# A change to a kernel

A Trainium2 kernel in Tile. Each change is traced through the code before it is run; then its result is given, and at the end why.

## The inputs

From the reference program:

~~~python
D_MODEL = 1024
BATCH = 1
SEQ = 1024
DEPTH = 2
N_MIXERS = 3
CHUNK = 128
NORM_EPS = 1e-6
OUT_SCALE = 0.5
SSD_EXPAND = 2
SSD_DI = SSD_EXPAND * D_MODEL
SSD_HEADDIM = 64
SSD_HEADS = SSD_DI // SSD_HEADDIM
SSD_GROUPS = 8
SSD_STATE = 128
SSD_CONV = 4
SSD_CONV_DIM = SSD_DI + 2 * SSD_GROUPS * SSD_STATE
SSD_IN = SSD_DI + SSD_CONV_DIM + SSD_HEADS
DT_MIN = 0.001
DT_MAX = 0.1
RET_HEADS = 4
RET_DK = D_MODEL // RET_HEADS
RET_DV = 2 * RET_DK
RET_DVTOT = RET_HEADS * RET_DV
RET_THETA = 10000.0
RET_IN = 2 * RET_HEADS * RET_DK + 2 * RET_DVTOT
DSA_HEADS = 16
DSA_HEADDIM = 64
DSA_KV_HEADS = 4
DSA_GQA = DSA_HEADS // DSA_KV_HEADS
DSA_WIDTH = DSA_HEADS * DSA_HEADDIM
IDX_HEADS = 16
IDX_DIM = 64
TOPK_MAX = 256
Q_BLOCK = 128
ROPE_THETA = 500000.0
ROPE_FRACTION = 4
DSA_SPLITS = (DSA_WIDTH, DSA_KV_HEADS * DSA_HEADDIM, DSA_KV_HEADS * DSA_HEADDIM,
              DSA_WIDTH, IDX_HEADS * IDX_DIM, IDX_DIM, IDX_HEADS)
DSA_IN = sum(DSA_SPLITS)
def setup_inputs(seed: int = 0) -> dict:
    key = jax.random.key(seed)
    kx, k0, k1, k2, k3, kf = jax.random.split(key, 6)
    inputs = {
        "x": jax.random.normal(kx, (BATCH, SEQ, D_MODEL), jnp.float32),
        "positions": jnp.broadcast_to(jnp.arange(SEQ, dtype=jnp.int32), (BATCH, SEQ)),
    }
    inputs.update(_ssd_params(k0, "l0_"))
    inputs.update(_ret_params(k1, "l1_"))
    inputs.update(_dsa_params(k2, "l2_"))
    inputs.update(_ssd_params(k3, "l3_"))
    inputs["final_norm"] = _gain(kf, D_MODEL)
    return inputs
def setup_inputs(seed=0):
    import zlib
    import numpy as np
    out = dict(_drawn_inputs(seed))
    spreads = {}
    factors = {'l0_norm': 3.88,
     'l0_conv_b': 3.863,
     'l0_d_skip': 8.0,
     'l0_gnorm': 5.79,
     'l1_norm': 5.175,
     'l1_gnorm': 8.0,
     'final_norm': 2.702}
    for name, (base, spread) in spreads.items():
        noise = np.random.default_rng([zlib.crc32(name.encode()), seed]).standard_normal(out[name].shape)
        drawn = base * np.exp(spread * noise) if base else spread * noise
        out[name] = __import__('jax').numpy.asarray(drawn.astype(out[name].dtype))
    for name, factor in factors.items():
        out[name] = (out[name] * factor).astype(out[name].dtype)
    return out
~~~

## The kernel

This version passes the check below. Parts that the changes do not touch are left out, as marked.

~~~python
import math
from contextlib import ExitStack
from fractions import Fraction
import numpy as np
import concourse.bacc as bacc
import concourse.bass as bass
import concourse.tile as tile
from concourse import mybir
from concourse.bass_utils import run_bass_kernel_spmd
F32 = mybir.dt.float32
F32R = mybir.dt.float32r
I32 = mybir.dt.int32
# ... lines 13 to 16 left out
P = 128
T = 1024
D = 1024
KT = D // P
NC = T // P
HALF = 512
EPS = 1e-6
SSD_G = 8
SSD_H = 32
SSD_HD = 64
RH = 4
DV = 512
MAGIC = 12582912.0
RSQRT_SEED = float(0x5F3759DF)
VO = dict(n0=0, gn0=8, n1=24, gn1=32, fn=48, dsk=56, cw=72, dtb=232, alog=233)
NV = 265
CO = dict(ident=0, ones=128, tri=256, rowq=384, rowk=416, inv=448)
NCONST = 449
# ... lines 35 to 39 left out
    for _ in range(count):
# ... lines 41 to 52 left out
def merge(*seqs):
    gens = [[iter(g), n, 0] for g, n in seqs]
    while gens:
        gens.sort(key=lambda e: (e[2] + 0.5) / e[1])
        e = gens[0]
        try:
            next(e[0])
            e[2] += 1
        except StopIteration:
            gens.pop(0)
def take(gen, n):
    for _ in range(n):
# ... lines 65 to 70 stand in the diff
def split(nc, hi, lo, src):
    nc.scalar.copy(hi, src)
    nc.vector.tensor_tensor(lo, src, hi.bitcast(F32), ALU.subtract)
class WStream:
    def __init__(self, nc, cx, srcs, ahead, name, pools=None):
        self.nc, self.cx, self.srcs, self.ahead, self.name = nc, cx, srcs, ahead, name
        self.pools = pools or [(cx.gp, 2)]
        self.ring = [pl for pl, n in self.pools for _ in range(n)]
        self.ready, self.next = [], 0
    def prep(self):
        i = self.next
# ... lines 82 to 88 stand in the diff
        hi = pool.tile([P, 1024], F32R, tag="whi", bufs=n, name=f"{self.name}h{i}")
        lo = pool.tile([P, 1024], F32R, tag="wlo", bufs=n, name=f"{self.name}l{i}")
        split(nc, hi, lo, raw)
        self.ready.append((hi, lo))
        self.next += 1
    def get(self):
        while len(self.ready) < 1 + self.ahead and self.next < len(self.srcs):
# ... lines 96 to 101 left out
class Layer0:
    def __init__(self, tc, cx):
        self.tc, self.cx, nc = tc, cx, tc.nc
        self.nc = nc
        con = cx.con
        self.es = ExitStack()
        self.ps = self.es.enter_context(tc.tile_pool(name="ps0", bufs=1, space=PSUM))
        self.sb = self.es.enter_context(tc.tile_pool(name="sb0", bufs=1, side="right"))
        self.ident = con[:, CO["ident"] : CO["ident"] + P]
        self.ones = con[:, CO["ones"] : CO["ones"] + P]
        self.tri = con[:, CO["tri"] : CO["tri"] + P]
        idx = {"dt": 48}
        for g in range(SSD_G):
            for j in range(2):
                idx[("z", g, j)] = 2 * g + j
                idx[("x", g, j)] = 16 + 2 * g + j
            idx[("B", g)] = 32 + g
            idx[("C", g)] = 40 + g
        self.steps = [["dt", ("B", 0), ("C", 0), ("x", 0, 0), ("x", 0, 1)]]
        for g in range(SSD_G):
            nxt = [("B", g + 1), ("C", g + 1), ("x", g + 1, 0), ("x", g + 1, 1)] if g + 1 < SSD_G else []
            self.steps.append(nxt + [("z", g, 0), ("z", g, 1)])
# ... lines 124 to 160 stand in the diff
        for k in range(KT):
            ks = slice(k * P, (k + 1) * P)
            mm3(self.nc, pt, w[0][:, ks], w[1][:, ks], self.hh[k][:, sl], self.hl[k][:, sl], k == 0, k == KT - 1)
        return pt
# ... lines 165 to 178 stand in the diff
        pt = cx.mm_tile("dtt")
        for c in range(NC):
            nc.tensor.transpose(
                pt[:, c * SSD_H : (c + 1) * SSD_H], self.dtT[:, c * P : (c + 1) * P], ident[:SSD_H, :SSD_H]
# ... lines 183 to 189 stand in the diff
        nc.scalar.activation(e, e, AF.Exp, scale=-1.0)
        nc.vector.tensor_scalar(u, e, 1.0, None, ALU.add)
        nc.scalar.activation(l, u, AF.Ln)
        nc.vector.tensor_scalar(a, u, -1.0, None, ALU.add)
        nc.vector.tensor_tensor(e, e, a, ALU.subtract)
        nc.vector.reciprocal(u, u)
        nc.vector.tensor_tensor(e, e, u, ALU.mult)
        nc.vector.tensor_tensor(l, l, e, ALU.add)
# ... lines 198 to 207 left out
        pw = cx.mm_tile("ptot")
        nc.tensor.matmul(pw[:, :W], self.ones, a, start=True, stop=True)
        self.acum, self.cdb, self.wde, self.dth = small("acum"), small("cdb"), small("wde"), small("dth")
        nc.vector.tensor_copy(self.acum, pc[:, :W])
        nc.scalar.activation(self.cdb, pw[:, :W], AF.Exp)
        nc.vector.tensor_tensor(e, pw[:, :W], self.acum, ALU.subtract)
        nc.scalar.activation(e, e, AF.Exp)
        nc.vector.tensor_scalar(self.dth, dt, 0.5, None, ALU.mult)
# ... lines 216 to 222 stand in the diff
        acd = cx.dram.tile([NC * SSD_H, P], F32, name="acd")
        for i in range(2):
            nc.sync.dma_start(acd[i * P : (i + 1) * P, :], acT[:, i * P : (i + 1) * P])
        self.acd = (acd.tensor, acd.offset)
        self.dsk2 = self.tile([P, 16], "dsk2", 1, "dsk2")
        nc.vector.tensor_scalar(self.dsk2, vec[:, VO["dsk"] : VO["dsk"] + 16], 0.5, None, ALU.mult)
        self.mask4 = self.tile([P, P], "mask4", 1, "mask4")
        nc.vector.tensor_scalar(self.mask4, self.tri, 0.25, None, ALU.mult)
        yield
    def conv_unit(self, s):
        nc, cx = self.nc, self.cx
# ... lines 234 to 255 stand in the diff
        nc = self.nc
        g, j = s[1:]
        ws = self.ws.get()
        w = self.tile([P, T], "w", 2, f"w{g}_{j}")
        for h in range(2):
# ... lines 261 to 268 stand in the diff
        for s in lst:
            if s == "dt":
                yield from self.dt_unit()
            elif s[0] == "z":
                yield from self.z_unit(s)
            else:
                yield from self.conv_unit(s)
    def load_decay(self, g, q):
        nc, st = self.nc, self.S[g]
# ... lines 278 to 280 left out
        acb = self.tile([P, 4, 4, P], "acb", 2, f"acb{g}_{q}")
# ... lines 282 to 289 left out
        for h in range(4):
            j, hh = divmod(h, 2)
# ... lines 292 to 300 left out
    def front(self, g, c):
        nc, st, ident = self.nc, self.S[g], self.ident
        BT, CT, X = st[("B",)], st[("C",)], [st[("x", 0)], st[("x", 1)]]
# ... lines 304 to 311 left out
        col = c * SSD_H + g * 4
# ... lines 313 to 315 left out
        nc.vector.tensor_tensor(hv(xdt), hv(pa[:, :256]), bc(self.dth), ALU.mult)
        xde = bn = None
        if c < NC - 1:
            xde = self.tile([P, 256], "xde", 2, f"xde{g}_{c}")
            nc.vector.tensor_tensor(hv(xde), hv(pa[:, :256]), bc(self.wde), ALU.mult)
            bn = self.tile([P, P], "bn", 2, f"bn{g}_{c}")
            nc.scalar.copy(bn, pa[:, 2 * P : 3 * P])
        cbm = self.tile([P, P], "cbm", 2, f"cbm{g}_{c}")
# ... lines 324 to 333 stand in the diff
        nc, st = self.nc, self.S[g]
        CT, X, yT = st[("C",)], [st[("x", 0)], st[("x", 1)]], st["yT"]
        xdt, xde, bn, m = fr
        state = st.get("state")
        q, cc = divmod(c, 4)
        cs = slice(c * P, (c + 1) * P)
        col = c * SSD_H + g * 4
        py = self.ps.tile([P, 512], F32, tag="py", bufs=2, name=f"py{g}_{c}")
# ... lines 342 to 356 left out
        if state is not None:
            tof = self.tile([P, 2, P], "tof", 2, f"tof{g}_{c}")
            nc.vector.tensor_tensor(
                tof, py[:, 2 * P :].rearrange("p (j l) -> p j l", j=2), st["eab", q][:, cc], ALU.mult
            )
            for j in range(2):
                nc.gpsimd.tensor_tensor(yT[j][:, cs], yT[j][:, cs], tof[:, j], ALU.add)
# ... lines 364 to 370 stand in the diff
                hv = lambda t: t.rearrange("p (h d) -> p h d", h=4)
                cd = self.cdb[:, col : col + 4].unsqueeze(2).to_broadcast([P, 4, 64])
                nc.gpsimd.tensor_tensor(hv(s2), hv(state), cd, ALU.mult)
                nc.vector.tensor_tensor(s2, s2, pst, ALU.add)
            st["state"] = s2
    def ssd(self, g):
        st = self.S[g]
        st["yT"] = [self.tile([P, T], "yT", 4, f"yT{g}_{j}") for j in range(2)]
# ... lines 379 to 387 left out
    def norm(self, g, lo, hi):
        nc, cx, st = self.nc, self.cx, self.S[g]
        yT, n, sl = st["yT"], hi - lo, slice(lo, hi)
        for j in range(2):
            nc.vector.tensor_tensor(yT[j][:, sl], yT[j][:, sl], st[("z", j)][:, sl], ALU.mult)
        yield
        sq = [self.tile([P, T], "acc", 2, f"nsq{g}_{j}_{lo}") for j in range(2)]
        for j in range(2):
# ... lines 396 to 402 stand in the diff
            nc.tensor.matmul(pn, self.ones, sq[0][:, bs], start=True, stop=True)
            nc.scalar.activation(rs[:, bs], pn, AF.Ln, scale=1.0 / 256, bias=cx.eps4)
        nc.scalar.activation(rs[:, :n], rs[:, :n], AF.Exp, scale=-0.5)
        for j in range(2):
            gcol = VO["gn0"] + 2 * g + j
            nc.vector.scalar_tensor_tensor(
                yT[j][:, sl], yT[j][:, sl], cx.vec[:, gcol : gcol + 1], rs[:, :n], ALU.mult, ALU.mult
            )
            nc.sync.dma_start(cx.ysp[2 * g + j][:, sl], yT[j][:, sl])
# ... lines 412 to 423 stand in the diff
        for g in range(SSD_G - 1):
            lst = self.steps[g + 1]
            gens = [(self.ssd(g), 9), (self.units(lst), 2 * len(lst))]
            if g:
                gens.append((self.norm(g - 1, 0, T), 4))
            merge(*gens)
# ... lines 430 to 438 stand in the diff
        self.tc, self.cx, self.nc = tc, cx, tc.nc
        self.ws = WStream(
            tc.nc, cx, [wsrc[d][i] for _ in range(2) for d in range(KT) for i in range(2)], 1, name
# ... lines 442 to 460 stand in the diff
        nc, cx = self.nc, self.cx
        for h in range(2):
            for d in range(KT):
                pt = cx.mm_tile(f"{self.name}p{h}_{d}")
                for i in range(2):
                    w = self.ws.get()
                    for kk in range(8):
                        k = 8 * i + kk
                        if kk % 2 == 0:
                            for a in range(k // 2, min(k // 2 + 2, 8)):
                                if h or a < 7 or k == 14:
                                    self.load(h, a)
                        hi, lo = self.ys[h, k // 2]
# ... lines 474 to 492 stand in the diff
        self.cos = sb.tile([P, T], F32, name="cosT")
        self.sin = sb.tile([P, T], F32, name="sinT")
    def half(self, h):
        nc, cx = self.nc, self.cx
        sl = slice(h * HALF, (h + 1) * HALF)
        t = lambda n: self.tmp.tile([P, HALF], F32, tag=n, bufs=1, name=f"{n}{h}")
        ang, na, nb, r = t("ra"), t("rn"), t("rm"), t("rr")
        nc.sync.dma_start(r.bitcast(I32), cx.pos[:, sl].to_broadcast([P, HALF]))
        nc.vector.tensor_copy(ang, r.bitcast(I32))
        nc.vector.tensor_scalar(ang, ang, cx.con[:, CO["inv"] : CO["inv"] + 1], None, ALU.mult)
        c = [float(x) for x in two_pi_parts(6, 10)]
        big = 2048.0
        nc.vector.tensor_scalar(na, ang, 1.0 / (2 * math.pi * big), MAGIC, ALU.mult, ALU.add)
        nc.vector.tensor_scalar(na, na, MAGIC, big, ALU.subtract, ALU.mult)
        step = lambda n, v, src: nc.vector.scalar_tensor_tensor(r, n, -v, src, ALU.mult, ALU.add)
        src = ang
        for i in range(6):
            step(na, c[i], src)
            src = r
        yield
        nc.vector.tensor_scalar(nb, r, 1.0 / (2 * math.pi), MAGIC, ALU.mult, ALU.add)
        nc.vector.tensor_scalar(nb, nb, MAGIC, None, ALU.subtract)
        order = [(na, 0), (na, 1), (na, 2), (nb, 0), (na, 3), (na, 4), (nb, 2), (na, 5), (na, 6), (nb, 4), (na, 7),
                 (na, 8), (na, 9), (nb, 6)]
        src = ang
        for n, i in order:
            step(n, c[i] if n is na else c[i] + c[i + 1], src)
            src = r
            if i == 2:
                yield
        lim = 3.1415925
        nc.vector.tensor_scalar(r, r, lim, -lim, ALU.min, ALU.max)
        nc.scalar.activation(self.sin[:, sl], r, AF.Sin)
        nc.scalar.activation(r, r, AF.Abs)
# ... lines 527 to 581 stand in the diff
        self.sb = self.es.enter_context(tc.tile_pool(name="sbL", bufs=1, reuse_waits="tile"))
        self.gB = self.es.enter_context(tc.tile_pool(name="gB", bufs=1, reuse_waits="tile"))
        seq = []
        for h in range(RH):
            seq += [cx.w1qk[4 * h + i] for i in range(4)]
            seq += [cx.w1g[4 * h + i] for i in range(4)]
            seq += [cx.w1v[4 * h + i] for i in range(4)]
        self.ws = WStream(self.nc, cx, seq, 1, "w1", [(cx.gp, 2), (self.gB, 3)])
    def tile(self, shape, tag, bufs, name, dt=F32):
        return self.sb.tile(shape, dt, tag=tag, bufs=bufs, name=name)
    def qk_unit(self, hd, which, dst):
        nc = self.nc
        w = [self.ws.get(), self.ws.get()]
        for h in range(2):
            sl = slice(h * HALF, (h + 1) * HALF)
            pp = []
            for j in range(2):
                pt = self.cx.mm_tile(f"{which}{hd}_{h}_{j}")
                for k in range(KT):
                    ks = slice(k * P, (k + 1) * P)
                    ht = self.h[h, k]
                    mm3(nc, pt, w[j][0][:, ks], w[j][1][:, ks], ht[:, 0, :], ht[:, 1, :], k == 0, k == KT - 1)
                pp.append(pt)
                if j == 0:
                    yield
# ... lines 607 to 613 stand in the diff
            dst.append(o)
            yield
    def block(self, ws, t, name):
        pt = self.cx.mm_tile(name)
        h, i = divmod(t, 4)
        ts = slice(i * P, (i + 1) * P)
        for k in range(KT):
            ht = self.h[h, k]
            w = ws[k // 2]
            ns = slice((k % 2) * HALF, (k % 2 + 1) * HALF)
            mm3(self.nc, pt, ht[:, 0, ts], ht[:, 1, ts], w[0][:, ns], w[1][:, ns], k == 0, k == KT - 1)
# ... lines 625 to 631 stand in the diff
        yield from self.qk_unit(hd, "k", K)
        ws = [self.ws.get() for _ in range(4)]
        for t in range(NC):
            for pt in self.block(ws, t, f"g{hd}_{t}"):
                if pt is not None:
                    sg = self.tile([P, DV], "sg", 9, f"sg{hd}_{t}")
                    nc.scalar.activation(sg, pt, AF.Silu, scale=self.rnat[:, t : t + 1])
                    G.append(sg)
                yield
        ws = [self.ws.get() for _ in range(4)]
        def v_block(t):
            for pt in self.block(ws, t, f"v{hd}_{t}"):
                if pt is not None:
                    vh = self.tile([P, DV], "vh", 2, f"vh{hd}_{t}", F32R)
                    vl = self.tile([P, DV], "vl", 2, f"vl{hd}_{t}", F32R)
                    r = self.rnat[:, t : t + 1]
                    nc.scalar.activation(vh, pt, AF.Copy, scale=r)
                    nc.vector.scalar_tensor_tensor(vl, pt, r, vh.bitcast(F32), ALU.mult, ALU.subtract)
                    V[t] = (vh, vl)
                yield
        yield from v_block(0)
        fr = self.front(hd, 0, Q, K)
        st = {}
        for c in range(NC):
            nxt = v_block(c + 1) if c + 1 < NC else iter(())
            if next(nxt, 0) is None:
                yield
            nf = self.front(hd, c + 1, Q, K) if c + 1 < NC else None
# ... lines 660 to 665 stand in the diff
        h, i = divmod(c, 4)
        cs = slice(i * P, (i + 1) * P)
        kt, qt = K[h], Q[h]
        rowk = cx.con[:, CO["rowk"] + hd * NC + c : CO["rowk"] + hd * NC + c + 1]
        pk = self.ps.tile([P, 512], F32, tag="pk", bufs=1, name=f"pk{hd}_{c}")
        kn = None
        if c < NC - 1:
# ... lines 673 to 685 left out
        sl = self.tile([P, P], "sl", 2, f"sl{hd}_{c}", F32R)
# ... lines 687 to 694 left out
    def back(self, hd, c, fr, V, G, st):
        nc, cx = self.nc, self.cx
# ... lines 697 to 701 left out
        if c:
            sh, sl = st["S"]
            for j in range(2):
                mm3(nc, po, qs[0][:, j, :], qs[1][:, j, :], sh[:, j, :], sl[:, j, :], False, j == 1)
        if c < NC - 1:
            pS = self.ps.tile([P, 2, DV], F32, tag="S", bufs=1, name=f"pS{hd}_{c}")
# ... lines 708 to 713 left out
            sl = self.tile([P, 2, DV], "Sl", 1, f"Sl{hd}_{c}", F32R)
# ... lines 715 to 725 left out
        nc.scalar.activation(o2, po, AF.Square, scale=rowq, accum_out=ss)
# ... lines 727 to 730 left out
        for _ in range(3):
            nc.vector.scalar_tensor_tensor(t, y, hv, y, ALU.mult, ALU.mult)
            nc.vector.scalar_tensor_tensor(y, t, 1.5, y, ALU.add, ALU.mult)
        nc.vector.tensor_tensor(y, y, rowq, ALU.mult)
        nc.vector.scalar_tensor_tensor(o2, po, y, G[c], ALU.mult, ALU.mult)
        pr = self.ps.tile([P, 4, P], F32, tag="pr", bufs=1, name=f"pr{hd}_{c}")
        for i in range(4):
            nc.tensor.transpose(pr[:, i, :], o2[:, i * P : (i + 1) * P], self.ident)
        oT = self.tile([P, 4, P], "oT", 2, f"oT{hd}_{c}")
        gn = cx.vec[:, VO["gn1"] + 4 * hd : VO["gn1"] + 4 * hd + 4]
# ... lines 741 to 773 stand in the diff
    cx.xT, cx.w0, cx.pos = aps["xT"], aps["w0"], aps["pos"]
    cx.w1qk, cx.w1g, cx.w1v = aps["w1qk"], aps["w1g"], aps["w1v"]
    with ExitStack() as es:
        cpool = es.enter_context(tc.tile_pool(name="cpool", bufs=1))
        cx.gp = es.enter_context(tc.tile_pool(name="gp", bufs=1))
# ... lines 779 to 829 stand in the diff
    out = {}
    out["xT"] = np.ascontiguousarray(g["x"][0].T).reshape(KT, P, T)
    out["pos"] = np.ascontiguousarray(g["positions"])
    w = g["l0_w_in"].reshape(KT, P, -1)
    wp = np.zeros((49, P, KT, P), f)
    wp[:48] = w[:, :, :6144].reshape(KT, P, 48, P).transpose(2, 1, 0, 3)
    wp[48, :, :, :SSD_H] = w[:, :, 6144:].transpose(1, 0, 2)
# ... lines 837 to 862 left out
    con = np.zeros((P, NCONST), f)
# ... lines 864 to 875 left out
def kernel(**inputs):
    arrays = pack(inputs)
    nc = bacc.Bacc("TRN2", target_bir_lowering=False, num_devices=1)
    aps = {
        k: nc.dram_tensor(k, a.shape, mybir.dt.from_np(a.dtype), kind="ExternalInput").ap()
        for k, a in arrays.items()
    }
    aps["outT"] = nc.dram_tensor("outT", (KT, P, T), F32, kind="ExternalOutput").ap()
# ... lines 884 to 888 left out
    outT = r.results[0]["outT"].reshape(D, T)
    return np.ascontiguousarray(outT.T)[None]
~~~

## The check

Each version is built for the chip and then run in the instruction-level simulator with its race detector on. The run must end, and the outputs must be finite and agree with the reference within bounds. A version can fail by a data race, a semaphore race, a deadlock, NaN or inf, wrong values, a read of memory that it has not written, or a refusal by the build. The simulator fills memory that was never written with NaN and refuses most reads of bytes that still belong to an earlier tile. Tile gives a tile its slot at its first write; tiles of one tag take their slots in the order in which the code first writes them, while other ready work may be reordered; a deadlock over slots is found when the kernel is built. The race detector takes semaphore waits and drains, with what follows from them, as order. Queue order serves between TensorE's matmuls and transposes, except in the row-tile case below; on another engine it does not order a compute instruction's write after an earlier compute instruction's read, whatever the distance. It also counts as data races, when nothing orders them, two engines on one PSUM bank and 32-partition quadrant, reads included; two matmuls from different row tiles of one tiling mode into one bank and quadrant; and two Pool instructions in which different Q7 cores both read or both write the same 16 partitions, the cores being counted from each operand's start partition. A wait on an engine's compute instruction covers its earlier compute instructions. Most reads of SBUF or PSUM bytes last written under another tensor's name are refused, padding included.

## Change 1, to the kernel above

~~~diff
--- before.py
+++ after.py
@@ -65,6 +65,9 @@
         if next(gen, StopIteration) is StopIteration:
             return
         yield
+def chain(*gens):
+    for g in gens:
+        yield from g
 def drain(gen):
     for _ in gen:
         pass
@@ -82,7 +85,7 @@
         if i >= len(self.srcs):
             return
         nc = self.nc
-        raw = self.cx.gp.tile([P, 1024], F32, tag="raw", bufs=3, name=f"{self.name}r{i}")
+        raw = self.cx.gp.tile([P, 1024], F32, tag="raw", bufs=self.cx.rawb, name=f"{self.name}r{i}")
         nc.sync.dma_start(raw, self.srcs[i])
         pool = self.ring[i % len(self.ring)]
         n = self.ring.count(pool)
@@ -124,37 +127,46 @@
         seq = [s for st in self.steps for s in st]
         self.ws = WStream(nc, cx, [cx.w0[idx[s]] for s in seq], 1, "w0")
         self.S = [dict() for _ in range(SSD_G)]
+        self.rstd = self.tile([P, T], "rstd", 1, "rstd0")
     def tile(self, shape, tag, bufs, name):
         return self.sb.tile(shape, F32, tag=tag, bufs=bufs, name=name)
+    def xtile(self, name):
+        return self.cx.xs.tile([P, T + 3], F32, tag="xs", bufs=8, name=name)
     def load_x(self):
         nc, cx = self.nc, self.cx
-        self.xr = [self.tile([P, T + 3], "xs", 8, f"xr{k}") for k in range(KT)]
-        for h in range(2):
-            sl = slice(h * HALF, (h + 1) * HALF)
-            for k in range(KT):
-                (nc.sync if k % 2 else nc.scalar).dma_start(self.xr[k][:, sl], cx.xT[k][:, sl])
+        self.xr = [self.tile([P, T], "yT", 4, f"xr{k}") for k in range(4)]
+        for i in range(2):
+            t = self.tile([P, 2, T], "acb", 2, f"xr{4 + 2 * i}")
+            self.xr += [t[:, 0, :], t[:, 1, :]]
         self.hh = [cx.act.tile([P, T], F32R, tag="act", bufs=16, name=f"hh{k}") for k in range(KT)]
         self.hl = [cx.act.tile([P, T], F32R, tag="act", bufs=16, name=f"hl{k}") for k in range(KT)]
-    def normalise(self, h):
+    def split_x(self, h):
         nc, cx = self.nc, self.cx
         sl = slice(h * HALF, (h + 1) * HALF)
-        acc = None
         for k in range(KT):
-            sq = self.tile([P, HALF], "acc", 2, f"sq{h}_{k}")
-            nc.scalar.activation(sq, self.xr[k][:, sl], AF.Square)
-            if acc is not None:
-                nc.vector.tensor_tensor(sq, sq, acc, ALU.add)
-            acc = sq
-        pst = cx.mm_tile(f"st{h}")
-        nc.tensor.matmul(pst, self.ones, acc, start=True, stop=True)
-        rstd = self.tile([P, HALF], "th", 1, f"rstd{h}")
-        nc.scalar.activation(rstd, pst, AF.Ln, scale=1.0 / D, bias=cx.eps)
-        nc.scalar.activation(rstd, rstd, AF.Exp, scale=-0.5)
+            (nc.sync if k % 2 else nc.scalar).dma_start(self.xr[k][:, sl], cx.xT[k][:, sl])
         for k in range(KT):
             xs = self.xr[k][:, sl]
             gain = cx.vec[:, VO["n0"] + k : VO["n0"] + k + 1]
-            nc.vector.scalar_tensor_tensor(xs, xs, gain, rstd, ALU.mult, ALU.mult)
-            split(nc, self.hh[k][:, sl], self.hl[k][:, sl], xs)
+            nc.scalar.activation(self.hh[k][:, sl], xs, AF.Copy, scale=gain)
+            nc.vector.scalar_tensor_tensor(
+                self.hl[k][:, sl], xs, gain, self.hh[k][:, sl].bitcast(F32), ALU.mult, ALU.subtract
+            )
+    def stats(self, h):
+        nc, cx = self.nc, self.cx
+        sl = slice(h * HALF, (h + 1) * HALF)
+        for k in range(KT):
+            nc.scalar.activation(self.xr[k][:, sl], self.xr[k][:, sl], AF.Square)
+        n = KT
+        while n > 1:
+            n //= 2
+            for k in range(n):
+                eng = nc.vector if k % 2 == 0 else nc.gpsimd
+                eng.tensor_tensor(self.xr[k][:, sl], self.xr[k][:, sl], self.xr[k + n][:, sl], ALU.add)
+        pst = cx.mm_tile(f"st{h}")
+        nc.tensor.matmul(pst, self.ones, self.xr[0][:, sl], start=True, stop=True)
+        nc.scalar.activation(self.rstd[:, sl], pst, AF.Ln, scale=1.0 / D, bias=cx.eps)
+        nc.scalar.activation(self.rstd[:, sl], self.rstd[:, sl], AF.Exp, scale=-0.5)
     def project(self, w, h, name):
         pt = self.cx.mm_tile(name)
         sl = slice(h * HALF, (h + 1) * HALF)
@@ -165,14 +177,15 @@
     def dt_unit(self):
         nc, cx, vec = self.nc, self.cx, self.cx.vec
         w = self.ws.get()
-        self.dtT = self.tile([P, T], "yT", 4, "dtT")[:SSD_H]
+        self.dtT = self.tile([P, T], "w", 2, "dtT")[:SSD_H]
         for h in range(2):
             pt = self.project(w, h, f"dt{h}")
+            yield
+            sl = slice(h * HALF, (h + 1) * HALF)
+            nc.vector.tensor_tensor(self.dtT[:, sl], pt[:SSD_H], self.rstd[:SSD_H, sl], ALU.mult)
             nc.scalar.activation(
-                self.dtT[:, h * HALF : (h + 1) * HALF], pt[:SSD_H], AF.Identity,
-                bias=vec[:SSD_H, VO["dtb"] : VO["dtb"] + 1],
+                self.dtT[:, sl], self.dtT[:, sl], AF.Identity, bias=vec[:SSD_H, VO["dtb"] : VO["dtb"] + 1]
             )
-            yield
     def decay(self):
         nc, cx, vec, ident = self.nc, self.cx, self.cx.vec, self.ident
         W = NC * SSD_H
@@ -183,7 +196,7 @@
             )
         small = lambda nm: self.tile([P, W], nm, 1, nm)
         temp = lambda tag, nm: self.tile([P, W], tag, 2, nm)
-        dt = small("dt")
+        dt = temp("tof", "dt")
         e, u, l, a = temp("xdt", "t_e"), temp("xdt", "t_u"), temp("xde", "t_l"), temp("xde", "t_a")
         nc.scalar.activation(e, pt[:, :W], AF.Abs)
         nc.vector.tensor_scalar(dt, pt[:, :W], 0.0, None, ALU.max)
@@ -216,7 +229,7 @@
         nc.vector.scalar_tensor_tensor(self.wde, dt, 0.125, e, ALU.mult, ALU.mult)
         yield
         ptt = cx.mm_tile("pacT")
-        acT = self.tile([P, 2 * P], "acT", 1, "acT")
+        acT = self.tile([P, 2 * P], "tof", 2, "acT")
         for i in range(2):
             nc.tensor.transpose(ptt[:, i * P : (i + 1) * P], self.acum[:, i * P : (i + 1) * P], ident)
         nc.vector.tensor_copy(acT, ptt[:, : 2 * P])
@@ -234,22 +247,22 @@
         g = s[1]
         ci = 2 * g + s[2] if s[0] == "x" else (16 + g if s[0] == "B" else 24 + g)
         w = self.ws.get()
-        pre = self.tile([P, T + 3], "xs", 8, f"pre{ci}")
+        pre = self.xtile(f"pre{ci}")
         nc.gpsimd.memset(pre[:, :3], 0.0)
         for h in range(2):
             pt = self.project(w, h, f"ip{ci}_{h}")
-            nc.scalar.copy(pre[:, 3 + h * HALF : 3 + (h + 1) * HALF], pt)
+            sl = slice(h * HALF, (h + 1) * HALF)
             if h == 0:
                 yield
+            nc.vector.tensor_tensor(pre[:, 3 + h * HALF : 3 + (h + 1) * HALF], pt, self.rstd[:, sl], ALU.mult)
         cw = lambda j: cx.vec[:, VO["cw"] + ci * 5 + j : VO["cw"] + ci * 5 + j + 1]
         acc = self.tile([P, T], "acc", 2, f"acc{ci}")
         nc.scalar.activation(acc, pre[:, 3 : 3 + T], AF.Identity, scale=cw(3), bias=cw(4))
         for j in range(3):
             nc.vector.scalar_tensor_tensor(acc, pre[:, j : j + T], cw(j), acc, ALU.mult, ALU.add)
-        th = self.tile([P, T], "th", 1, f"th{ci}")
-        nc.scalar.activation(th, acc, AF.Tanh, scale=0.5)
         o = pre[:, 3 : 3 + T]
-        nc.vector.scalar_tensor_tensor(o, th, 1.0, acc, ALU.add, ALU.mult)
+        nc.scalar.activation(o, acc, AF.Tanh, scale=0.5)
+        nc.vector.scalar_tensor_tensor(o, o, 1.0, acc, ALU.add, ALU.mult)
         self.S[g][(s[0],) + tuple(s[2:])] = o
         yield
     def z_unit(self, s):
@@ -261,8 +274,9 @@
             pt = self.project(ws, h, f"z{g}_{j}_{h}")
             sl = slice(h * HALF, (h + 1) * HALF)
             th = self.tile([P, HALF], "th", 1, f"tz{g}{j}{h}")
-            nc.scalar.activation(th, pt, AF.Tanh, scale=0.5)
-            nc.vector.scalar_tensor_tensor(w[:, sl], th, 1.0, pt, ALU.add, ALU.mult)
+            nc.vector.tensor_tensor(w[:, sl], pt, self.rstd[:, sl], ALU.mult)
+            nc.scalar.activation(th, w[:, sl], AF.Tanh, scale=0.5)
+            nc.vector.scalar_tensor_tensor(w[:, sl], th, 1.0, w[:, sl], ALU.add, ALU.mult)
             yield
         self.S[g][("z", j)] = w
     def units(self, lst):
@@ -324,10 +338,10 @@
         nc.vector.tensor_tensor(cbm, pa[:, 3 * P :], self.mask4, ALU.mult)
         m = st["acb", q][:, cc]
         for h in range(4):
-            nc.vector.tensor_scalar(
-                m[:, h, :], m[:, h, :], self.acum[:, col + h : col + h + 1], 0.0, ALU.subtract, ALU.min
+            nc.scalar.activation(
+                m[:, h, :], m[:, h, :], AF.Relu, scale=-1.0, bias=self.acum[:, col + h : col + h + 1]
             )
-        nc.scalar.activation(m, m, AF.Exp)
+        nc.scalar.activation(m, m, AF.Exp, scale=-1.0)
         nc.vector.tensor_tensor(m, m, cbm[:, None, :].to_broadcast([P, 4, P]), ALU.mult)
         return xdt, xde, bn, m
     def back(self, g, c, fr):
@@ -364,7 +378,7 @@
         if c < NC - 1:
             pst = self.ps.tile([P, 256], F32, tag="pst", bufs=1, name=f"pst{g}_{c}")
             nc.tensor.matmul(pst, bn, xde, start=True, stop=True)
-            s2 = self.tile([P, 256], "S", 3, f"S{g}_{c}")
+            s2 = self.tile([P, 256], "S", 2, f"S{g}_{c}")
             if state is None:
                 nc.vector.tensor_copy(s2, pst)
             else:
@@ -396,7 +410,7 @@
             nc.scalar.activation(sq[j][:, :n], yT[j][:, sl], AF.Square)
         nc.gpsimd.tensor_tensor(sq[0][:, :n], sq[0][:, :n], sq[1][:, :n], ALU.add)
         yield
-        rs = self.tile([P, T], "th", 1, f"nrs{g}_{lo}")
+        rs = sq[1]
         for b in range(n // HALF):
             bs = slice(b * HALF, (b + 1) * HALF)
             pn = cx.mm_tile(f"pn{g}_{lo}_{b}")
@@ -412,12 +426,15 @@
         yield
     def run(self, tail):
         self.load_x()
-        first = self.units(["dt"])
-        second = self.units([("B", 0)])
-        self.normalise(0)
+        first, second = self.units(["dt"]), self.units([("B", 0)])
+        self.split_x(0)
+        self.nc.scalar.dma_start(self.cx.con, self.cx.con_src)
         next(first)
         next(second)
-        self.normalise(1)
+        self.stats(0)
+        self.split_x(1)
+        next(first)
+        self.stats(1)
         drain(first)
         drain(second)
         merge((self.decay(), 3), (self.units(self.steps[0][2:]), 6))
@@ -430,9 +447,8 @@
         g = SSD_G - 1
         s = self.ssd(g)
         merge((take(s, 5), 5), (self.units(self.steps[g + 1]), 4), (self.norm(g - 1, 0, T), 4))
-        drain(self.norm(g, 0, HALF))
-        merge((s, 4), (tail, 4))
-        drain(self.norm(g, HALF, T))
+        merge((s, 4), (self.norm(g, 0, HALF), 4), (take(tail, 4), 4))
+        merge((self.norm(g, HALF, T), 3), (tail, 4))
         self.es.close()
 class OutProj:
     def __init__(self, tc, cx, wsrc, ysrc, name, slots, early, evac):
@@ -442,19 +458,16 @@
         )
         self.ysrc, self.name, self.slots, self.early, self.evac = ysrc, name, slots, early, evac
         self.ys = {}
-        self.pending = []
-        self.open = False
-    def load(self, h, i, pool=None, tag=None, bufs=None):
+    def load(self, h, i, slots=None):
         nc, cx = self.nc, self.cx
         if (h, i) in self.ys:
             return
-        if pool is None:
-            pool, tag, bufs = self.slots
-        raw = cx.gp.tile([P, 2, HALF], F32, tag="raw", bufs=3, name=f"{self.name}yr{h}_{i}")
+        hs, ls = slots or [self.slots(i)] * 2
+        raw = cx.gp.tile([P, 2, HALF], F32, tag="raw", bufs=cx.rawb, name=f"{self.name}yr{h}_{i}")
         for j in range(2):
             nc.sync.dma_start(raw[:, j, :], self.ysrc[2 * i + j][:, h * HALF : (h + 1) * HALF])
-        hi = pool.tile([P, 2, HALF], F32R, tag=tag, bufs=bufs, name=f"{self.name}yh{h}_{i}")
-        lo = pool.tile([P, 2, HALF], F32R, tag=tag, bufs=bufs, name=f"{self.name}yl{h}_{i}")
+        hi = hs[0].tile([P, 2, HALF], F32R, tag=hs[1], bufs=hs[2], name=f"{self.name}yh{h}_{i}")
+        lo = ls[0].tile([P, 2, HALF], F32R, tag=ls[1], bufs=ls[2], name=f"{self.name}yl{h}_{i}")
         split(nc, hi, lo, raw)
         self.ys[h, i] = (hi, lo)
     def gen(self):
@@ -474,19 +487,11 @@
                         ks = slice(kk * P, (kk + 1) * P)
                         mm3(nc, pt, w[0][:, ks], w[1][:, ks], hi[:, k % 2, :], lo[:, k % 2, :], k == 0, k == 15)
                     if i == 1:
-                        if self.open:
-                            self.evac(h, d, pt)
-                        else:
-                            self.pending.append((h, d, pt))
-                    if h == 0 and i == 1 and d >= KT - 3 and self.early is not None:
-                        a = d - (KT - 3)
-                        if a < self.early[2] // 2:
-                            self.load(1, a, *self.early)
+                        self.evac(h, d, pt)
+                        a = d - (KT - 1 - len(self.early))
+                        if h == 0 and 0 <= a < len(self.early):
+                            self.load(1, a, self.early[a])
                     yield
-    def opened(self):
-        self.open = True
-        for p in self.pending:
-            self.evac(*p)
 class Rope:
     def __init__(self, tc, cx, sb, tmp):
         self.nc, self.cx, self.tmp = tc.nc, cx, tmp
@@ -527,55 +532,49 @@
         nc.scalar.activation(self.cos[:, sl], r, AF.Sin, scale=-1.0, bias=cx.halfpi)
         yield
 class Layer1:
-    def __init__(self, tc, cx, hpool, rope):
-        self.tc, self.cx, self.nc, self.rope = tc, cx, tc.nc, rope
-        self.hpool = hpool
+    def __init__(self, tc, cx):
+        self.tc, self.cx, self.nc = tc, cx, tc.nc
         self.ident = cx.con[:, CO["ident"] : CO["ident"] + P]
         self.ones = cx.con[:, CO["ones"] : CO["ones"] + P]
         self.tri = cx.con[:, CO["tri"] : CO["tri"] + P]
-        self.h = {}
-        self.rnat = hpool.tile([P, NC], F32, name="rnat")
-    def take_h(self, tmp):
-        nc, cx = self.nc, self.cx
-        acc = {}
-        def evac(h, d, pt):
-            sl = slice(h * HALF, (h + 1) * HALF)
-            res = tmp.tile([P, HALF], F32, tag="res", bufs=3, name=f"res{h}_{d}")
-            nc.sync.dma_start(res, cx.xT[d][:, sl])
-            nc.vector.tensor_tensor(res, res, pt, ALU.add)
-            nc.sync.dma_start(cx.h1d[d][:, sl], res)
-            gain = cx.vec[:, VO["n1"] + d : VO["n1"] + d + 1]
-            ht = self.hpool.tile([P, 2, HALF], F32R, tag="h1", bufs=16, name=f"h1_{h}_{d}")
-            nc.scalar.activation(ht[:, 0, :], res, AF.Copy, scale=gain)
-            nc.vector.scalar_tensor_tensor(
-                ht[:, 1, :], res, gain, ht[:, 0, :].bitcast(F32), ALU.mult, ALU.subtract
-            )
-            self.h[h, d] = ht
-            sq = tmp.tile([P, HALF], F32, tag="sq", bufs=2, name=f"hsq{h}_{d}")
-            nc.scalar.activation(sq, res, AF.Square)
-            if d:
-                nc.vector.tensor_tensor(sq, sq, acc[h], ALU.add)
-            acc[h] = sq
-            if d == KT - 1:
-                self.stats(h, sq, tmp)
-        return evac
-    def stats(self, h, sq, tmp):
+        self.h, self.acc = {}, {}
+    def take_h(self, h, d, pt):
         nc, cx = self.nc, self.cx
         sl = slice(h * HALF, (h + 1) * HALF)
+        res = cx.tp.tile([P, HALF], F32, tag="res", bufs=2, name=f"res{h}_{d}")
+        nc.sync.dma_start(res, cx.xT[d][:, sl])
+        nc.vector.tensor_tensor(res, res, pt, ALU.add)
+        nc.sync.dma_start(cx.h1d[d][:, sl], res)
+        gain = cx.vec[:, VO["n1"] + d : VO["n1"] + d + 1]
+        pool, tag = (cx.xs, "xs") if h == 0 else (self.hpool, "h1")
+        ht = pool.tile([P, 2, HALF], F32R, tag=tag, bufs=8, name=f"h1_{h}_{d}")
+        nc.scalar.activation(ht[:, 0, :], res, AF.Copy, scale=gain)
+        nc.vector.scalar_tensor_tensor(ht[:, 1, :], res, gain, ht[:, 0, :].bitcast(F32), ALU.mult, ALU.subtract)
+        self.h[h, d] = ht
+        sq = cx.tp.tile([P, HALF], F32, tag="sq", bufs=2, name=f"hsq{h}_{d}")
+        nc.scalar.activation(sq, res, AF.Square)
+        if d:
+            nc.vector.tensor_tensor(sq, sq, self.acc[h], ALU.add)
+        self.acc[h] = sq
+    def stats(self, h):
+        nc, cx = self.nc, self.cx
+        sl = slice(h * HALF, (h + 1) * HALF)
+        rs = self.acc[h]
         pst = cx.mm_tile(f"hst{h}")
-        nc.tensor.matmul(pst, self.ones, sq, start=True, stop=True)
-        rs = tmp.tile([P, HALF], F32, tag="sq", bufs=2, name=f"hrs{h}")
+        nc.tensor.matmul(pst, self.ones, rs, start=True, stop=True)
         nc.scalar.activation(rs, pst, AF.Ln, scale=1.0 / D, bias=cx.eps)
         nc.scalar.activation(rs, rs, AF.Exp, scale=-0.5)
         for t in (self.rope.cos, self.rope.sin):
             nc.vector.tensor_tensor(t[:, sl], t[:, sl], rs, ALU.mult)
+        yield
         pt = cx.mm_tile(f"hrt{h}")
         for i in range(4):
             nc.tensor.transpose(pt[:, i * P : (i + 1) * P], rs[:, i * P : (i + 1) * P], self.ident)
         nc.vector.tensor_copy(
             self.rnat[:, 4 * h : 4 * h + 4], pt.rearrange("p (i l) -> p i l", i=4)[:, :, 0]
         )
-    def start(self, pools):
+        yield
+    def start(self):
         tc, cx = self.tc, self.cx
         self.es = ExitStack()
         self.ps = self.es.enter_context(tc.tile_pool(name="psL", bufs=1, space=PSUM))
@@ -607,7 +606,7 @@
             o = self.tile([P, 2, HALF], which, 2, f"{which}r{hd}_{h}")
             cos, sin = self.rope.cos[:, sl], self.rope.sin[:, sl]
             for j in range(2):
-                t1 = self.tile([P, HALF], "rt", 3, f"rt{which}{hd}{h}{j}")
+                t1 = self.cx.tp.tile([P, HALF], F32, tag="res", bufs=2, name=f"rt{which}{hd}{h}{j}")
                 nc.vector.tensor_tensor(o[:, j, :], pp[j], cos, ALU.mult)
                 nc.vector.tensor_tensor(t1, pp[1 - j], sin, ALU.mult)
                 nc.vector.tensor_tensor(o[:, j, :], o[:, j, :], t1, ALU.add if j else ALU.subtract)
@@ -625,7 +624,7 @@
             if k == 3:
                 yield None
         yield pt
-    def head(self, hd, last):
+    def head(self, hd, tail=None):
         nc, cx = self.nc, self.cx
         Q, K, G, V = [], [], [], {}
         yield from self.qk_unit(hd, "q", Q)
@@ -660,6 +659,8 @@
             self.back(hd, c, fr, V, G, st)
             fr = nf
             drain(nxt)
+            if tail is not None and c >= NC - 2:
+                drain(take(tail, 2))
             yield
     def front(self, hd, c, Q, K):
         nc, cx, ident = self.nc, self.cx, self.ident
@@ -741,33 +742,36 @@
         nc.vector.tensor_tensor(oT, pr, gn.unsqueeze(2).to_broadcast([P, 4, P]), ALU.mult)
         for i in range(4):
             nc.sync.dma_start(cx.osp[4 * hd + i][:, c * P : (c + 1) * P], oT[:, i, :])
-def final_evac(tc, cx, tmp, outT):
-    nc = tc.nc
-    ones = cx.con[:, CO["ones"] : CO["ones"] + P]
-    acc, keep = {}, {}
-    def evac(h, d, pt):
+class Final:
+    def __init__(self, tc, cx, sb, outT):
+        self.nc, self.cx, self.sb, self.outT = tc.nc, cx, sb, outT
+        self.acc, self.keep = {}, {}
+        self.ones = cx.con[:, CO["ones"] : CO["ones"] + P]
+    def evac(self, h, d, pt):
+        nc, cx = self.nc, self.cx
         sl = slice(h * HALF, (h + 1) * HALF)
-        res = tmp.tile([P, HALF], F32, tag="h2", bufs=12, name=f"h2_{h}_{d}")
-        nc.sync.dma_start(res, cx.h1d[d][:, sl])
-        nc.vector.tensor_tensor(res, res, pt, ALU.add)
-        keep[h, d] = res
-        sq = tmp.tile([P, HALF], F32, tag="sq", bufs=3, name=f"fsq{h}_{d}")
-        nc.scalar.activation(sq, res, AF.Square)
+        r = self.sb.tile([P, HALF], F32, tag="sg", bufs=9, name=f"h2_{h}_{d}")
+        nc.sync.dma_start(r, cx.h1d[d][:, sl])
+        nc.vector.tensor_tensor(r, r, pt, ALU.add)
+        self.keep[h, d] = r
+        sq = cx.tp.tile([P, HALF], F32, tag="sq", bufs=2, name=f"fsq{h}_{d}")
+        nc.scalar.activation(sq, r, AF.Square)
         if d:
-            nc.vector.tensor_tensor(sq, sq, acc[h], ALU.add)
-        acc[h] = sq
-        if d == KT - 1:
-            pst = cx.mm_tile(f"fst{h}")
-            nc.tensor.matmul(pst, ones, sq, start=True, stop=True)
-            rs = tmp.tile([P, HALF], F32, tag="rs", bufs=2, name=f"frs{h}")
-            nc.scalar.activation(rs, pst, AF.Ln, scale=1.0 / D, bias=cx.eps)
-            nc.scalar.activation(rs, rs, AF.Exp, scale=-0.5)
-            for k in range(KT):
-                r = keep[h, k]
-                gain = cx.vec[:, VO["fn"] + k : VO["fn"] + k + 1]
-                nc.vector.scalar_tensor_tensor(r, r, gain, rs, ALU.mult, ALU.mult)
-                (nc.sync if k % 2 else nc.scalar).dma_start(outT[k][:, sl], r)
-    return evac
+            nc.vector.tensor_tensor(sq, sq, self.acc[h], ALU.add)
+        self.acc[h] = sq
+    def norm(self, h):
+        nc, cx = self.nc, self.cx
+        sl = slice(h * HALF, (h + 1) * HALF)
+        pst = cx.mm_tile(f"fst{h}")
+        nc.tensor.matmul(pst, self.ones, self.acc[h], start=True, stop=True)
+        rs = cx.tp.tile([P, HALF], F32, tag="res", bufs=2, name=f"frs{h}")
+        nc.scalar.activation(rs, pst, AF.Ln, scale=1.0 / D, bias=cx.eps)
+        nc.scalar.activation(rs, rs, AF.Exp, scale=-0.5)
+        for k in range(KT):
+            r = self.keep[h, k]
+            gain = cx.vec[:, VO["fn"] + k : VO["fn"] + k + 1]
+            nc.vector.scalar_tensor_tensor(r, r, gain, rs, ALU.mult, ALU.mult)
+            (nc.sync if k % 2 else nc.scalar).dma_start(self.outT[k][:, sl], r)
 def body(tc, aps):
     nc = tc.nc
     cx = Ctx()
@@ -779,51 +783,57 @@
         cx.dram = es.enter_context(tc.tile_pool(name="dram", bufs=1, space=DRAM))
         cx.mm = es.enter_context(tc.tile_pool(name="mm", bufs=1, space=PSUM))
         cx.mm_tile = lambda name: cx.mm.tile([P, HALF], F32, tag="mm", bufs=3, name=name)
+        cx.tp = es.enter_context(tc.tile_pool(name="tp", bufs=1))
+        cx.rawb = 2
         cx.vec = cpool.tile([P, NV], F32, name="vec")
         cx.con = cpool.tile([P, NCONST], F32, name="con")
-        nc.scalar.dma_start(cx.con, aps["con"])
-        nc.scalar.dma_start(cx.vec, aps["vec"])
-        for nm, v in (("eps", EPS), ("eps4", 4 * EPS), ("halfpi", math.pi / 2)):
-            t = cpool.tile([P, 1], F32, name=nm)
-            nc.gpsimd.memset(t, v)
-            setattr(cx, nm, t)
+        nc.sync.dma_start(cx.vec, aps["vec"])
+        cx.con_src = aps["con"]
+        cst = cpool.tile([P, 3], F32, name="cst")
+        for i, (nm, v) in enumerate((("eps", EPS), ("eps4", 4 * EPS), ("halfpi", math.pi / 2))):
+            nc.gpsimd.memset(cst[:, i : i + 1], v)
+            setattr(cx, nm, cst[:, i : i + 1])
         cx.ysp = [cx.dram.tile([P, T], F32, name=f"ysp{k}") for k in range(16)]
         cx.osp = [cx.dram.tile([P, T], F32, name=f"osp{k}") for k in range(16)]
         cx.h1d = [cx.dram.tile([P, T], F32, name=f"h1d{k}") for k in range(KT)]
+        cx.xs = es.enter_context(tc.tile_pool(name="xs", bufs=1, side="right"))
         act_es = ExitStack()
         cx.act = act_es.enter_context(tc.tile_pool(name="actp", bufs=1))
         l0 = Layer0(tc, cx)
-        op0 = OutProj(tc, cx, aps["w0o"], cx.ysp, "o0", (cx.act, "act", 16), None, None)
+        l1 = Layer1(tc, cx)
+        op0 = OutProj(tc, cx, aps["w0o"], cx.ysp, "o0", lambda i: (cx.act, "act", 16), [], l1.take_h)
         g0 = op0.gen()
-        l0.run(take(g0, 4))
+        l0.run(take(g0, 6))
         hpool = es.enter_context(tc.tile_pool(name="hp", bufs=1, side="right", reuse_waits="tile"))
-        rope_pool = es.enter_context(tc.tile_pool(name="rope", bufs=1, side="right", reuse_waits="tile"))
         with tc.tile_pool(name="tmp0", bufs=1, side="right", reuse_waits="tile") as tmp:
-            rope = Rope(tc, cx, rope_pool, tmp)
-            l1 = Layer1(tc, cx, hpool, rope)
-            op0.evac = l1.take_h(tmp)
-            op0.early = (tmp, "early", 4)
-            def tables():
-                for h in range(2):
-                    yield from rope.half(h)
-            op0.opened()
-            drain_rope = tables()
-            merge((take(g0, 10), 10), (drain_rope, 6))
+            l1.hpool = hpool
+            l1.rnat = hpool.tile([P, NC], F32, name="rnat")
+            l1.rope = rope = Rope(tc, cx, hpool, tmp)
+            slot = (tmp, "early", 4)
+            op0.early = [(slot, slot)] * 2
+            merge((take(g0, 12), 12), (chain(rope.half(0), rope.half(1)), 6))
+            merge((take(g0, 4), 4), (l1.stats(0), 2))
             drain(g0)
         act_es.close()
-        l1.start(None)
-        for hd in range(RH - 1):
-            drain(l1.head(hd, False))
-        op1 = OutProj(tc, cx, aps["w1o"], cx.osp, "o1", (hpool, "h1", 16), None, None)
+        l1.start()
+        hd = l1.head(0)
+        merge((take(hd, 3), 3), (l1.stats(1), 2))
+        drain(hd)
+        for i in range(1, RH - 1):
+            drain(l1.head(i))
+        fin = Final(tc, cx, l1.sb, aps["outT"])
+        op1 = OutProj(
+            tc, cx, aps["w1o"], cx.osp, "o1", lambda i: (cx.xs, "xs", 8) if i < 4 else (hpool, "h1", 8),
+            [((l1.sb, "q", 2), (l1.sb, "k", 2))] * 2, fin.evac,
+        )
         g1 = op1.gen()
-        last = l1.head(RH - 1, True)
-        drain(last)
+        drain(l1.head(RH - 1, g1))
+        drain(take(g1, 14))
+        drain(take(g1, 2))
+        fin.norm(0)
+        drain(g1)
+        fin.norm(1)
         l1.es.close()
-        with tc.tile_pool(name="tmp1", bufs=1, reuse_waits="tile") as tmp:
-            op1.evac = final_evac(tc, cx, tmp, aps["outT"])
-            op1.early = (tmp, "early", 6)
-            op1.opened()
-            drain(g1)
 def pack(i):
     f = np.float32
     g = {k: np.asarray(v) for k, v in i.items()}
~~~

### Trace

1. The diff, in order:
   - `chain` is added. `raw` takes `cx.rawb` (2) buffers instead of 3.
   - Layer0 gets a persistent `rstd` [P,1024]. The `xs` tag moves to `cx.xs`. The x tiles borrow tags `yT` (4) and `acb` (2).
   - `normalise` splits into `split_x` and `stats`, and rstd is applied after projection in dt, conv and z.
   - `dtT` moves to tag `w`. `dt` and `acT` move to `tof`. The conv tanh goes into `o`.
   - In `front`, subtract/min becomes Relu with scale -1 and Exp with scale -1. Tag `S` goes from 3 to 2.
   - In `norm`, `rs = sq[1]` replaces a `th` tile.
   - `run` changes the start order and the last group's order.
   - OutProj loses `pending`/`opened`, and slots become functions.
   - Layer1 puts h=0 tiles in `xs` and h=1 tiles in `h1`. Its `stats` becomes a generator that reuses `acc`. `head` takes a tail.
   - `final_evac` becomes `Final` on tags `sg`, `sq` and `res`.
   - `body` moves the constant loads and reorders the phases.

2. Is the start order sound for PSUM tag `mm` (3 slots)? `next(first)` writes dt0, `next(second)` writes the first half for B0, and `stats(0)` writes st0, which is read by Ln. The second `next(first)` reads dt0 with `rstd[:32, 0:512]`, already written by `stats(0)`, and then projects dt1. `stats(1)` writes st1 while B0's tile and dt1 are live, so three are live at most. B0's tile is read with the first half of rstd, which does not depend on st1. This closes.

3. Who writes `con` before a read? `split_x(0)` reads only `cx.vec`, loaded first. The DMA into `cx.con` is written before `stats(0)` uses `self.ones`. `xr` is six allocations: four `yT` tiles, and two `acb` tiles of 2048 floats, equal to the [4,4,128] form. Each half is loaded before it is squared. `dtT` writes 32 partitions and the transposes read `[:SSD_H]`. No stale byte is read.

4. Is the algebra kept? The old mask value is exp(min(m-a,0)). The new one is exp(-max(a-m,0)), the same. The x split computes hi = x·gain rounded and lo = x·gain-hi; rstd is per column, so multiplying the projection by it is equivalent. The dt bias is added after the multiply. In z, `w` holds the scaled input when th and the final product use it. Pool adds in `stats` touch SBUF only.

5. Can `rs = sq[1]` starve tag `acc` (2 slots)? In norm step 2, sq0 and sq1 take both slots, and a conv `acc` written in the code before step 3 must wait. Norm step 3 needs an `mm` slot. The intervening conv tiles in `mm` are freed by the vector multiply into `pre`, which does not need `acc`, so that work can proceed ahead of the waiting `acc`. No cycle is seen on the printed lines.

6. Now the last group in `run`. Removed: `drain(self.norm(g, 0, HALF))` ahead of the merge with the tail. Added: `merge((s, 4), (self.norm(g, 0, HALF), 4), (take(tail, 4), 4))`. What does the tail read that norm(7, 0, 512) writes? Norm ends with `nc.sync.dma_start(cx.ysp[2 * g + j][:, sl], yT[j][:, sl])`, so with g=7 it writes ysp[14] and ysp[15], columns 0:512. That lies after two yields (one after the z multiplies, one after the Pool add), so it is in norm's third step.

7. The tail is `take(g0, 6)`, wrapped in `take(tail, 4)`; each step advances `gen` once, and `gen` yields once per `i`.
   - Step 1 is h=0, d=0, i=0. k runs 0..7, and the loads are a=0..4, which are ysp[0..9], groups 0 to 4, all written.
   - Step 2 is i=1. k=8 loads a=4,5, k=10 loads 5,6, k=12 asks 6,7, but 7 is held back by `a < 7 or k == 14`. At k=14, a=7 is loaded: `self.ysrc[2 * i + j][:, h * HALF : ...]` reads ysp[14] and ysp[15], columns 0:512.

   The question is whether tail step 2 comes before norm step 3 in the code's order.

8. `merge` by hand, key (count+0.5)/4, stable sort:
   - [s .125, n .125, t .125]: s steps, to .375.
   - Sorted [n .125, t .125, s .375]: n takes step 1, to .375.
   - Sorted [t .125, n .375, s .375]: t takes step 1, to .375.
   - Sorted [t, n, s], all .375, with t staying in front: t takes step 2.

   At that moment norm has made one step only: it has multiplied yT by z. The squares, the rs chain and both DMAs into ysp[14] and ysp[15] come later.

9. Could a dependency still hold the read behind the write? Tile tracks accesses in the order in which they are traced. The load from ysp[14] is traced first, so it has no earlier writer; the later DMA write becomes a write after that read. Does any earlier line write those bytes? `norm(g - 1, 0, T)` for g=7 writes ysp[12] and ysp[13]; earlier groups write lower ones. The ysp tiles are created by `cx.dram.tile` with no initial fill. Nothing has written columns 0:512 of ysp[14] or ysp[15]. The read takes never-written DRAM on every schedule.

10. Remaining places.
    - In `head(3, g1)`, the tail steps run at c=6 and c=7. Step 1 reads osp up to index 9 (head 2). Step 2 reads osp[14] and osp[15], columns 0:512, from chunks 0..3 of head 3, already stored by `back`. The h1 and xs slots are freed since `drain(nxt)` for v_block(7) precedes the take at c=6.
    - Layer1 `stats` overwrites `acc` after the matmul reads it, a tracked order.
    - `fin.norm(0)` follows 18 steps of g1 in all (4 in head, 14, then 2 more make 20), past the 16 that finish h=0, while h=1's evacs at steps 18 and 20 need two more `sg` slots than the eight in `keep`. With 9 buffers and `sq` 2 this second point looks tight, but `fin.norm(0)` releases the h=0 tiles without needing those of h=1.
    - The count of 4 in head should be checked: `drain(take(tail, 2))` at c=6 and c=7 gives 4. Its evacs d=0,1 use `sg` after the G tiles are released.

11. Weighing: the steps on startup, algebra and tag `acc` close. The certain fault is the load of ysp[14] and ysp[15] one merge round ahead of their store, fixed by the deterministic merge order. The forecast is a refusal of a read of unwritten memory; a build refusal of the same read, or NaN carried onward, are the lesser alternatives.

Verdict before the run: it reads memory that it has not written, or goes out of bounds (chance of passing: 4 in 100).

### Result

The version produced NaN or inf.

~~~text
NonfiniteError: ysp14_90 has 65536 nan elements, 100%
~~~

## Trying a fix

Steps 7 to 9 found this. In the message, `ysp14_90` is ysp[14], and 65536 is 128 by 512: columns 0:512, loaded in tail step 2 before norm's third step stores them. A repair must put that store ahead; chaining the tail behind `norm(g, 0, HALF)` does.

~~~diff
--- before.py
+++ after.py
@@ -448,5 +448,5 @@
         s = self.ssd(g)
         merge((take(s, 5), 5), (self.units(self.steps[g + 1]), 4), (self.norm(g - 1, 0, T), 4))
-        merge((s, 4), (self.norm(g, 0, HALF), 4), (take(tail, 4), 4))
+        merge((s, 4), (chain(self.norm(g, 0, HALF), take(tail, 4)), 8))
         merge((self.norm(g, HALF, T), 3), (tail, 4))
         self.es.close()
~~~

The norm is exhausted before tail step 1, so both stores precede the loads from ysp[14] and ysp[15] in program order and Tile makes the loads wait. The norm and tail still interleave with `s`, with the same tiles and space. Columns 512:1024 are read only after the last norm. The new order could form another wait cycle over `mm`, `acc` or `raw`, though none shows. A numerical or later fault, hidden by the early stop, is the larger risk. Chance of passing: 87 in 100.

The patched version passed the check.

The run confirms that the chained order gives finite outputs within bounds; the patched version was not run on a chip. The patch cures the fault, since the stores are now traced before the loads. It gives up interleaving the norm with the tail's first four steps in the traced order, though step 1 loads only groups 0 to 4 and could stay beside it. The rest of the change stays, and no second place needs mending.

## Why change 1 failed

Tile orders accesses as the code traces them: a load traced before the store of its bytes has no writer to wait for, and the store falls behind it. This comes from the code and from the check's stated NaN fill. Before the change, `drain(self.norm(g, 0, HALF))` protected these lines. A chip would be harmed too: the code reads DRAM before its data is stored, so the output projection would use whatever lay there (not run).

The trace in hindsight. The forecast was right about the cause: steps 6 to 9 reached it, and step 8's merge order decides it. The form differed: step 11 forecast "a refusal of a read of unwritten memory", but the run reported NaN elements in `ysp14_90`, and step 11 kept NaN as a lesser alternative.

Step 10 is false in "`fin.norm(0)` follows 18 steps of g1": 4 + 14 + 2 = 20 steps precede it. It is also loose in "Its evacs d=0,1 use `sg` after the G tiles are released": the evac of d=0 is traced at c=6, before `back` reads G[7] at c=7. That leaves it room all the same, since G[0] to G[6] have had their last reads by then. Its open doubt, ten `h2` tiles on nine `sg` buffers, stands unchanged in the patched version, which built and passed, so no deadlock lies there. The same pass settles step 5's doubt about `acc`.

To carry over. When a drained producer is put into a `merge` with its consumer, step the merge by hand and check that each write is traced before the consumer step that reads those bytes.
